# A change to a kernel

A Trainium2 kernel in raw Bass. Each change is traced through the code before it is run; then its result is given, and at the end why.

## The inputs

From the reference program:

~~~python
D_MODEL = 1024
BATCH = 1
SEQ = 1024
DEPTH = 1
MLA_HEADS = 8
Q_LORA_RANK = 256
KV_LORA_RANK = 128
QK_NOPE_DIM = 64
QK_ROPE_DIM = 32
V_HEAD_DIM = 64
ROPE_THETA = 10000.0
Q_BLOCK = 128
SSM_GROUP = 16
SSM_GROUPS = 32
SSM_WIDTH = SSM_GROUP * SSM_GROUPS
SSM_STATE = 64
DT_MIN = 0.001
DT_MAX = 0.1
D_FF = 2816
FFN_RES = 0.5
EPS = 1e-6
N_BRANCH = 2
MAX_POS_OFFSET = 4096
OFF_CQ = 0
OFF_CKV = OFF_CQ + Q_LORA_RANK
OFF_KR = OFF_CKV + KV_LORA_RANK
OFF_U = OFF_KR + QK_ROPE_DIM
OFF_GA = OFF_U + SSM_WIDTH
OFF_GS = OFF_GA + D_MODEL
IN_PROJ = OFF_GS + D_MODEL
kernel_name = "hybrid_mla_s5_macaron_encoder"
~~~

The reference program's inputs, by name, type and shape:

~~~text
x: float32 [1, 1024, 1024]
positions: int32 [1, 1024]
ffn1_norm: float32 [1, 1024]
ffn1_w_gate: float32 [1, 1024, 2816]
ffn1_w_up: float32 [1, 1024, 2816]
ffn1_w_down: float32 [1, 2816, 1024]
mix_norm: float32 [1, 1024]
w_in: float32 [1, 1024, 2976]
q_norm: float32 [1, 256]
w_uq: float32 [1, 256, 768]
kv_norm: float32 [1, 128]
w_ukv: float32 [1, 128, 1024]
w_o_attn: float32 [1, 512, 1024]
ssm_lambda_re: float32 [1, 2, 32, 64]
ssm_lambda_im: float32 [1, 2, 32, 64]
ssm_log_dt: float32 [1, 2, 32]
ssm_b_re: float32 [1, 2, 32, 64, 16]
ssm_b_im: float32 [1, 2, 32, 64, 16]
ssm_c_re: float32 [1, 2, 32, 16, 64]
ssm_c_im: float32 [1, 2, 32, 16, 64]
ssm_d: float32 [1, 512]
w_glu: float32 [1, 512, 1024]
b_glu: float32 [1, 1024]
w_o_ssm: float32 [1, 512, 1024]
w_out: float32 [1, 1024, 1024]
ffn2_norm: float32 [1, 1024]
ffn2_w_gate: float32 [1, 1024, 2816]
ffn2_w_up: float32 [1, 1024, 2816]
ffn2_w_down: float32 [1, 2816, 1024]
final_norm: float32 [1024]
~~~

## The kernel

This version passes the check below. Parts that the changes do not touch are left out, as marked.

~~~python
import math
from contextlib import ExitStack
import numpy as np
import concourse.bass as bass
from concourse import mybir
F32 = mybir.dt.float32
F32R = mybir.dt.float32r
I32 = mybir.dt.int32
ALU = mybir.AluOpType
ACT = mybir.ActivationFunctionType
AX = mybir.AxisListType
def two_pi_parts():
# ... lines 13 to 24 left out
HALF = 512
# ... lines 26 to 58 left out
def newton(link, var, root, out, tmp):
    dve = link.eng
    link(dve.reciprocal(out, root))
    link(dve.tensor_tensor(tmp, out, out, ALU.mult))
    link(dve.tensor_tensor(tmp, tmp, var, ALU.mult))
    link(dve.tensor_scalar(tmp, tmp, -0.5, 1.5, ALU.mult, ALU.add))
    link(dve.tensor_tensor(out, out, tmp, ALU.mult))
def whole_turns(link, ang, turns, scale, quarter):
    dve = link.eng
    link(dve.tensor_scalar(turns, ang, scale, quarter, ALU.mult, ALU.add))
    link(dve.tensor_scalar(turns, turns, ROUND, None, ALU.add))
    link(dve.tensor_scalar(turns, turns, ROUND, None, ALU.subtract))
def take_off_turns(link, ang, turns, shift):
    dve = link.eng
    for part in TWO_PI_PARTS:
        link(dve.scalar_tensor_tensor(out=ang, in0=turns, scalar=-part, in1=ang, op0=ALU.mult, op1=ALU.add))
    link(dve.tensor_scalar(ang, ang, shift, None, ALU.add))
    link(dve.tensor_scalar(ang, ang, PI_DOWN, -PI_DOWN, ALU.min, ALU.max))
class ColumnProduct:
# ... lines 78 to 80 left out
        self.K, self.S = w.shape[0] // P, S
# ... lines 82 to 117 left out
    def product(self, pe, n, ready=None):
# ... lines 119 to 121 left out
        for k in range(self.K):
            if ready:
                ready(k)
            for half in range(2):
                sl = slice(half * HALF, (half + 1) * HALF)
# ... lines 127 to 129 left out
class RowProduct:
# ... lines 131 to 147 left out
        for at, cols in parts:
            sp.dma_start(self.raw[n % 2][:, at:at + cols.stop - cols.start], w[k * P:(k + 1) * P, cols]).then_inc(self.raw_in[n % 2], 16)
    def arrived(self, n):
        units = self.units()
        return sum(16 * len(self.jobs[units[i][0]][1]) for i in range(n % 2, n + 1, 2))
# ... lines 153 to 187 left out
    def wait_bank(self, eng, j, m):
        if m < ST - 1:
            eng.wait_ge(self.mm_done, j * (ST - 1) + m + 1)
        else:
            eng.wait_ge(self.k_done, sum(1 for u in self.units() if u[0] <= j))
class Norm:
# ... lines 194 to 196 left out
        self.gain, self.rows, self.ident = gain, rows, ident
# ... lines 198 to 208 left out
    def act(self, act):
        rest = slice(0, ST - self.AHEAD)
# ... lines 211 to 220 left out
    def dve_rows(self, dve, i):
# ... lines 222 to 224 left out
        dve.scalar_tensor_tensor(out=self.xn[:, n % 2, :], in0=self.rows[:, m, :], scalar=self.stat[:, 3, m:m + 1],
                                 in1=self.gb[:], op0=ALU.mult, op1=ALU.mult).then_inc(self.s_xn, 1)
# ... lines 227 to 237 left out
    def dve(self, dve):
        st, rest = self.stat, slice(0, ST - self.AHEAD)
# ... lines 240 to 242 left out
        dve.tensor_scalar(st[:, 1, rest], st[:, 0, rest], 1.0 / D, EPS, ALU.mult, ALU.add).then_inc(self.s_var, 1)
# ... lines 244 to 267 left out
class Rstd:
    def __init__(self, stat, s_var, s_sqrt, s_link):
        self.stat, self.s_var, self.s_sqrt, self.s_link = stat, s_var, s_sqrt, s_link
    def var(self, dve, g, sl):
        dve.tensor_scalar(self.stat[:, 1, sl], self.stat[:, 0, sl], 1.0 / D, EPS, ALU.mult, ALU.add).then_inc(self.s_var, 1)
# ... lines 273 to 284 left out
QR, KVR, NOPE, ROPE, VH, HEADS = 256, 128, 64, 32, 64, 8
# ... lines 286 to 292 left out
class Tables:
    CHUNK_AT, CHUNKS, PAIR = 35, 16, 2
    def __init__(self, nc, ctx, w, psum, ident, ring_at, tail_at, E_dram, C_dram, kern_dram, lam8_dram):
        sem = semaphores(nc, ctx, "tb")
        at = lambda n, s, where: nc.alloc_sbuf_tensor_at(f"tb_{n}", s, F32, offset=where)
        KB = 1024
# ... lines 299 to 328 left out
    def sync(self, sp):
# ... lines 330 to 332 left out
        for d in range(2):
            h = slice(64 * d, 64 * d + 64)
# ... lines 335 to 342 left out
    def sync_chunk(self, sp, ch):
        s, g = self.s, slice(self.PAIR * ch, self.PAIR * (ch + 1))
# ... lines 345 to 423 left out
    def vector(self, dve):
        s, sc, pw, lam = self.s, self.sc, self.pw, self.lam
        link = Chain(dve, s["dve"])
        mul = lambda o, a, b: link(dve.tensor_tensor(o, a, b, ALU.mult))
# ... lines 428 to 504 left out
        link(dve.tensor_scalar(lam8[:, 1, 1], pw[:, T, 1], -1.0, None, ALU.mult))
        F_, B_ = slice(0, 64), slice(64, 128)
# ... lines 507 to 515 left out
        for ch in range(self.CHUNKS):
            yield from self.until("dve", self.CHUNK_AT + 7 * ch + 8)
            g = slice(self.PAIR * ch, self.PAIR * (ch + 1))
# ... lines 519 to 523 left out
    def gpsimd(self, pool, ch):
        s, g = self.s, slice(self.PAIR * ch, self.PAIR * (ch + 1))
# ... lines 526 to 531 left out
        def outer(o, p0, v0, p1, v1, op, done, i):
            pool.tensor_tensor(o, power(p0), chan(v0), ALU.mult).then_inc(s["free"], 1)
# ... lines 534 to 539 left out
            pool.tensor_tensor(self.tmp[:], power(p1), chan(v1), ALU.mult).then_inc(s["free"], 1)
# ... lines 541 to 564 left out
def ffn_map(base):
    KB = 1024
# ... lines 567 to 571 left out
def ffn_phase(nc, tag, gain, w_gate, w_up, w_down, rows, ident, psum, hidden, residual, x=None, finish=None, tables=None, ahead=0, following=None, loaded=None):
    with Phase(nc) as ctx:
        sb = lambda n, s, d=F32: ctx.enter_context(nc.sbuf_tensor(f"{tag}_{n}", s, d))
        sem = semaphores(nc, ctx, tag)
        KB = 1024
        where, total = ffn_map(-(-nc.sbuf_base // 32) * 32)
        sb("space", [P, total // 4])
        at = lambda n, s, d, region, off=0: nc.alloc_sbuf_tensor_at(f"{tag}_{n}", s, d, offset=where[region] + off)
# ... lines 580 to 583 left out
        S = at("S", [P, 4, KH, P], F32, "S")
# ... lines 585 to 596 left out
        left, right = slice(0, HALF), slice(HALF, D)
# ... lines 598 to 613 left out
        s_sum, s_hi, s_lo, s_mm = map(sem, ("sum", "hi", "lo", "mm"))
# ... lines 615 to 624 left out
        FGROUPS = (slice(0, 4), slice(4, 6), slice(6, 8))
# ... lines 626 to 631 left out
        tile = lambda m: slice(m % QUAD * P, (m % QUAD + 1) * P)
# ... lines 633 to 735 left out
        def _(act):
# ... lines 737 to 742 left out
            def squares(i):
                square(2 * i)
                square(2 * i + 1)
                norm.root(act, i - ahead // 2, slice(2 * i, 2 * i + 2))
# ... lines 747 to 759 left out
            def high(n, q):
                j = n % 2
                src = (raw[j][:, 0:4, 0:P], S[:, 1], raw[j][:, 4:8, 0:P], S[:, 2], S[:, 0], raw[j][:, 4:8, P:], S[:, 3])[q]
                summed = (0, 2, 0, 3, 1, 0, 4)[q]
# ... lines 764 to 767 left out
                if summed:
                    act.wait_ge(s_sum, 4 * n + summed)
# ... lines 770 to 870 left out
        def _(dve):
            def rstd(i):
                norm.inverse(dve, i - ahead // 2, slice(2 * i, 2 * i + 2))
            def variance(i):
                dve.wait_ge(s_sq, 2 * i + 2 - ahead)
                norm.var(dve, i - ahead // 2, slice(2 * i, 2 * i + 2))
            def scaled(m):
                if m == 0:
                    dve.wait_ge(s_gain, 16)
                if x is None:
                    dve.wait_ge(s_kept[m], 16)
                dve.scalar_tensor_tensor(out=rows[:, m, :], in0=rows[:, m, :], scalar=stat[:, 3, m:m + 1],
                                         in1=gb[:], op0=ALU.mult, op1=ALU.mult).then_inc(s_xn, 1)
            def normalised(i):
                variance(i)
                rstd(i)
                scaled(2 * i)
                scaled(2 * i + 1)
# ... lines 889 to 934 left out
            def matrix(n):
# ... lines 936 to 938 left out
                for q in range(PRODUCTS):
# ... lines 940 to 943 left out
                    if q == 2 and j:
# ... lines 945 to 947 left out
                        dve.tensor_tensor(h[:, 0], bank(a), g[:, 0], ALU.mult).then_inc(s_h11, 1)
# ... lines 949 to 969 left out
                if j:
                    dve.wait_ge(s_grest, p + 1)
                    dve.wait_ge(s_c12, n + 1)
                    dve.tensor_tensor(h[:, 1:4], h[:, 1:4], g[:, 1:4], ALU.mult).then_inc(s_h, 1)
# ... lines 974 to 979 left out
            def into(out, src, done, round_, i):
                if round_:
                    dve.wait_ge(done, (round_ - 1) * QUAD + i + 1)
                dve.scalar_tensor_tensor(out=out, in0=src, scalar=0.5, in1=out, op0=ALU.mult, op1=ALU.add).then_inc(done, 1)
# ... lines 984 to 1005 left out
            def spread(i):
# ... lines 1007 to 1021 left out
            def final_row(i):
# ... lines 1023 to 1025 left out
                dve.scalar_tensor_tensor(out=rows[:, m, :], in0=rows[:, m, :], scalar=stat[:, 3, i:i + 1], in1=fgain[:],
                                         op0=ALU.mult, op1=ALU.mult).then_inc(s_y, 1)
# ... lines 1028 to 1042 left out
            for v in range(UNITS):
# ... lines 1044 to 1058 left out
                if q == 5 and 4 <= k < 8:
                    spread(k - 4)
# ... lines 1061 to 1082 left out
        def _(pool):
# ... lines 1084 to 1095 left out
            def sums(n, part=slice(0, 4)):
# ... lines 1097 to 1220 left out
def project_phase(nc, w, rows, ident, psum, nT_hi, nT_lo, u, kept, latent_rows, trig_rows, E_dram):
    with Phase(nc) as ctx:
# ... lines 1223 to 1227 left out
        latent = [(0, slice(0, OFF_U)), (OFF_U, slice(OFF_KR + half, OFF_U)), (OFF_U + half, slice(OFF_KR, OFF_KR + half))]
        def lhs(j, k, m):
            sl = slice(m * P, (m + 1) * P) if j == 0 else slice(m, SEQ, T)
            return nT_hi[:, k, sl], nT_lo[:, k, sl]
        rp = RowProduct(nc, ctx, "rp", [(w_in, latent, ZW), (w_in, [(0, slice(OFF_U, OFF_GA))], WIDTH)], lhs, psum)
        pos, ang, turns, cst = sb("pos", [P, SEQ], I32), sb("ang", [P, SEQ]), sb("turns", [P, SEQ]), sb("cst", [P, 4])
        gz, zstat = sb("gz", [P, QR + KVR]), sb("zstat", [P, 5, 2, ST])
        Rp, parts = slice(64, 128), (slice(0, QR), slice(QR, QR + KVR))
# ... lines 1236 to 1294 left out
        def _(dve):
            norm.dve(dve)
            link = Chain(dve, s_zlink)
            for n in range(NU):
                rp.low(dve, n)
                if n == 1:
# ... lines 1301 to 1303 left out
                    link(dve.tensor_scalar(ang[Rp], ang[Rp], cst[Rp, 0:1], None, ALU.mult))
# ... lines 1305 to 1309 left out
                if n == KT + 5:
                    dve.wait_ge(s_zsq, 2 * ST)
                    for i, part in enumerate(parts):
                        dve.tensor_scalar(zstat[:, 1, i], zstat[:, 0, i], 1.0 / (part.stop - part.start), EPS, ALU.mult, ALU.add).then_inc(s_zvar, 1)
# ... lines 1314 to 1318 left out
                if n >= KT + 6:
                    for m in range(ST // 2 * (n - KT - 6), ST // 2 * (n - KT - 5)):
                        for i, part in enumerate(parts):
                            dve.scalar_tensor_tensor(out=zrow[:, m, part], in0=zrow[:, m, part], scalar=zstat[:, 3, i, m:m + 1], in1=gz[:, part],
                                                     op0=ALU.mult, op1=ALU.mult).then_inc(s_zrow, 1)
# ... lines 1324 to 1366 left out
def ssm_phase(nc, w, rows, rows_at, ident, psum, nT_hi, nT_lo, u, gates, kern_dram, C_dram, lam8_dram):
    with Phase(nc) as ctx:
# ... lines 1369 to 1380 left out
        names = "lam d m c ut utc ud within wadd e ec zero mul sum scan fw bw y ysum gelu".split()
# ... lines 1382 to 1485 left out
        def _(pool):
            pool.wait_ge(s["d"], 16)
            for q in range(NQ):
# ... lines 1489 to 1491 left out
                g = slice(4 * q, 4 * q + 4)
                pool.tensor_tensor(u[:, g], u[:, g], Db[:, g].unsqueeze(2).broadcast_to([P, 4, T, SG]), ALU.mult).then_inc(s["ud"], 1)
# ... lines 1494 to 1496 left out
        def _(dve):
# ... lines 1498 to 1501 left out
            for q in range(NQ):
                g = slice(4 * q, 4 * q + 4)
# ... lines 1504 to 1508 left out
            for n in range(CH - 1):
                now = H[:, n:n + 1].rearrange("p a r g -> p a (r g)").broadcast_to([P, 2, 2 * GROUPS])
                dve.wait_ge(s["scan"], n + 1)
                dve.tensor_tensor(prod[:].rearrange("p c r g -> p c (r g)"), now, lam8[:].rearrange("p c r g -> p c (r g)"), ALU.mult).then_inc(s["mul"], 1)
                dve.wait_ge(s["mul"], n + 1)
                dve.tensor_tensor(H[:, n + 1], H[:, n + 1], prod[:, 0], ALU.add).then_inc(s["sum"], 1)
                dve.wait_ge(s["sum"], n + 1)
# ... lines 1516 to 1536 left out
def mixer_phase(nc, w, ident, psum, y, y_at, gates, partial, rows_at, latent_rows, trig_rows, aT_hi, aT_lo, woa):
    with Phase(nc) as ctx:
        sem = semaphores(nc, ctx, "mx")
        KB = 1024
        KD, HALF_R, LAG, SLOTS_P, PARTS = NOPE + ROPE, ROPE // 2, 2, 3, 2
        PROJECT_AT, QUERIES_AT = (0, 1, 4, 5), (2, 3)
        C, S, Rp = slice(64, 96), slice(96, 128), slice(64, 128)
        ctx.enter_context(nc.sbuf_tensor("mx_space", [P, ((MIXER_KB - 16) * KB + 64) // 4], F32))
        here = lambda n, sh, where, d=F32: nc.alloc_sbuf_tensor_at(f"mx_{n}", sh, d, offset=y_at + where)
        at = lambda n, sh, d, where: nc.alloc_sbuf_tensor_at(f"mx_{n}", sh, d, offset=rows_at + where)
        KT_hi, KT_lo = here("KT_hi", [P, 2, SEQ], 0, F32R), here("KT_lo", [P, 2, SEQ], 8 * KB, F32R)
        QT_hi, QT_lo = here("QT_hi", [P, 2, SEQ], 16 * KB, F32R), here("QT_lo", [P, 2, SEQ], 24 * KB, F32R)
        inv = here("inv", [P, 4, VH], 32 * KB)
        nmx, tot, recip = here("nmx", [P, SLOTS_P], 33 * KB), here("tot", [P, 2, 4], 33 * KB + 32), here("recip", [P, 2, 4], 33 * KB + 64)
        V = here("V", [P, HEADS, ST, 2 * VH], 34 * KB, F32R)
# ... lines 1552 to 1556 left out
        spread, scale = here("spread", [VH, HALF], 138 * KB), here("scale", [VH, HALF], 140 * KB)
# ... lines 1558 to 1561 left out
        att = at("att", [P, 2, HALF], F32, 24 * KB)
# ... lines 1563 to 1577 left out
        names = ("trig wv_in wv_hi wv_lo lt l_hi l_lo rot0 kr kr_hi kr_lo v_mm v_hi v_lo raw_in w_hi w_lo proj proj_act proj_dve rot q_sum q_hi q_lo "
                 "scores nmx exp recip inv inv_t scale tr tr_hi tr_lo pv spread sum av av_hi av_lo").split()
# ... lines 1580 to 1582 left out
        v_cols = w_ukv.rearrange("k (h c) -> k h c", h=HEADS)[:, :, NOPE:NOPE + VH]
        hs = lambda x: slice(x * HALF, (x + 1) * HALF)
        tile = lambda m: slice(m * P, (m + 1) * P)
        two = lambda ap: ap.rearrange("p (a b) -> p a b", a=2)
# ... lines 1587 to 1594 left out
        inv_out = psum[0:VH, 7, :]
# ... lines 1596 to 1607 left out
        def values_after(g):
            J, part = (g - 4 - LAG) // 4, (g - LAG) % 4
            return (J, part) if g >= 4 + LAG and part < 2 else None
        block = ctx.enter_context(nc.Block())
        @block.sync
        def _(sp):
            def load(n):
# ... lines 1615 to 1621 left out
                sp.dma_start(raw[:, 2 * P:], w_ukv[:, n * (NOPE + VH):n * (NOPE + VH) + NOPE]).then_inc(s["raw_in"], 16)
# ... lines 1623 to 1651 left out
        def _(pe):
            def project(n, x):
# ... lines 1654 to 1663 left out
                elif n:
                    pe.wait_ge(s["proj_act"], job)
                    pe.wait_ge(s["proj_dve"], job)
                    if n >= 2 and x in (0, 2):
                        pe.wait_ge(s["scale"], 2 * n - 3 + x // 2)
# ... lines 1669 to 1674 left out
            def scores(g):
                h, qt = g // ST, g % ST
                par = h % 2
                if qt == 0:
                    pe.wait_ge(s["q_lo"], h * 2 + 2)
# ... lines 1680 to 1707 left out
            def values(J, part):
                if part == 0:
                    pe.wait_ge(s["tr_lo"], (4 * J + 4) * PARTS)
                    if J:
                        pe.wait_ge(s["sum"], J)
# ... lines 1713 to 1750 left out
            for g in range(G + LAG + 2):
# ... lines 1752 to 1758 left out
                if values_after(g):
                    values(*values_after(g))
                    if values_after(g)[1] == 0:
                        inverses(values_after(g)[0])
# ... lines 1763 to 1765 left out
        def _(act):
# ... lines 1767 to 1771 left out
            def project(n, x):
                bank = job_bank(n, x)
                act.wait_ge(s["proj"], n * JOBS + x + 1)
                if x < 2:
                    if n:
                        act.wait_ge(s["q_lo"], (n - 1) * 2 + x + 1)
# ... lines 1778 to 1804 left out
            def scaled(J):
                act.wait_ge(s["inv_t"], J + 1)
                if J:
                    act.wait_ge(s["av"], J)
                act.copy(scale[:], inv_out).then_inc(s["scale"], 1)
            def spread_out(J):
                act.wait_ge(s["pv"], J + 1)
                if J:
                    act.wait_ge(s["av"], J)
                act.copy(spread[:], pv_out[VH:2 * VH]).then_inc(s["spread"], 1)
            def attended(J):
                h = J // 2
                rows = slice(h % 2 * VH, (h % 2 + 1) * VH)
                act.wait_ge(s["av"], J + 1)
                if J == 0:
                    for i in range(2):
                        act.wait_ge(s_o[i], 16 * KT // 2)
                act.copy(aT_hi[rows, h // 2, hs(J % 2)], att[rows, J % 2, :]).then_inc(s["av_hi"], 1)
# ... lines 1823 to 1826 left out
            def value(m):
                act.wait_ge(s["v_mm"], m + 1)
                act.copy(V[:, :, m, 0:VH], v_bank(m).rearrange("p (h v) -> p h v", h=HEADS)).then_inc(s["v_hi"], 1)
# ... lines 1830 to 1834 left out
            act.wait_ge(s["wv_in"], 16)
            act.copy(wv_hi[:], wv_raw[:]).then_inc(s["wv_hi"], 1)
            split(0)
            act.wait_ge(s_b, 16)
            for b in range(NB):
                if b == NB - 1:
                    for n in range(3):
                        wos.high(act, n)
                act.wait_ge(glu.mm_done, 2 * b + 1)
                if b:
                    act.wait_ge(glu.read[1], b)
                act.activation(two(sig[:]), glu.ps[0], ACT.Sigmoid, bias=bias[:, NB + b:NB + b + 1]).then_inc(glu.read[0], 1)
                glu.high(act, 2 * b + 3)
                act.wait_ge(glu.read[1], b + 1)
                act.copy(sT_hi[:, b, :], val[:, b % 2, :]).then_inc(s_vhi, 1)
                glu.high(act, 2 * b + 4)
                latent(2 * b)
                latent(2 * b + 1)
            for x in range(JOBS):
                project(0, x)
            for n in range(KT):
                wos.high(act, n + 3)
                if n == 1:
                    act.wait_ge(s["kr"], 2)
                    for par in range(2):
                        act.copy(KT_hi[C, par, :], krT[C, :]).then_inc(s["kr_hi"], 1)
                    for x in range(2):
                        queries(0, x)
                value(n)
            split(1)
            for g in range(G + LAG + 4):
                h, qt = g // ST, g % ST
                if 1 <= g <= G:
                    exponential(g - 1)
                if LAG <= g < G + LAG:
                    turned(g - LAG, 0)
                if g and values_after(g - 1):
                    if values_after(g - 1)[1] == 0:
                        scaled(values_after(g - 1)[0])
                    else:
                        spread_out(values_after(g - 1)[0])
                if LAG <= g < G + LAG and PARTS == 2:
                    turned(g - LAG, 1)
                if g < G and job_after(g):
                    project(*job_after(g))
                if h + 1 < HEADS and qt in QUERIES_AT:
                    queries(h + 1, QUERIES_AT.index(qt))
                if g >= 2 and values_after(g - 2) and values_after(g - 2)[1] == 1:
                    attended(values_after(g - 2)[0])
                if qt == 7 and h + 2 < HEADS:
                    split(h + 2)
                if h == HEADS - 1 and 1 <= qt <= 3:
                    woa.high(act, qt - 1)
        @block.vector
        def _(dve):
            def split(n):
                dve.wait_ge(s["w_hi"], n + 1)
                dve.tensor_tensor(w_lo[:], raw[:], w_hi[:].bitcast(F32), ALU.subtract).then_inc(s["w_lo"], 1)
            def project(n, x):
                bank = job_bank(n, x)
                dve.wait_ge(s["proj"], n * JOBS + x + 1)
                dve.wait_ge(s["proj_act"], n * JOBS + x + 1)
                if x < 2:
                    if n:
                        dve.wait_ge(s["q_lo"], (n - 1) * 2 + x + 1)
                    dve.scalar_tensor_tensor(out=rot[C, x, :], in0=bank[S], scalar=SCALE, in1=trig[S, hs(x)], op0=ALU.mult, op1=ALU.mult).then_inc(s["rot"], 1)
                    dve.scalar_tensor_tensor(out=qf[C, x, :], in0=bank[C], scalar=SCALE, in1=trig[C, hs(x)], op0=ALU.mult, op1=ALU.mult).then_inc(s["proj_dve"], 1)
                else:
                    dve.tensor_tensor(KT_lo[0:NOPE, n % 2, hs(x - 2)], bank[0:NOPE], KT_hi[0:NOPE, n % 2, hs(x - 2)].bitcast(F32), ALU.subtract).then_inc(s["proj_dve"], 1)
            def maximum(g):
                sl = g % SLOTS_P
                dve.wait_ge(s["scores"], g + 1)
                if g >= SLOTS_P:
                    dve.wait_ge(s["exp"], g - SLOTS_P + 1)
                dve.tensor_reduce(nmx[:, sl:sl + 1], psum[:, 2 * (g % 2):2 * (g % 2) + 2, :], AX.XY, ALU.max, negate=True).then_inc(s["nmx"], 1)
            def inverse(J):
                dve.wait_ge(s["exp"], 4 * J + 4)
                if J >= 2:
                    dve.wait_ge(s["inv"], J - 1)
                dve.reciprocal(recip[:, J % 2], tot[:, J % 2]).then_inc(s["recip"], 1)
# ... lines 1915 to 1930 stand in the diff
            def value(m):
                dve.wait_ge(s["v_hi"], m + 1)
                dve.tensor_tensor(V[:, :, m, VH:2 * VH], v_bank(m).rearrange("p (h v) -> p h v", h=HEADS), V[:, :, m, 0:VH].bitcast(F32), ALU.subtract).then_inc(s["v_lo"], 1)
            for n in range(NT):
                dve.wait_ge(s_hi, n + 1)
                dve.tensor_tensor(dest(yT_lo, n // 2, n % 2), bank(n), dest(yT_hi, n // 2, n % 2).bitcast(F32), ALU.subtract).then_inc(s_lo, 1)
                if n >= 3 and n < 6:
                    glu.low(dve, n - 3)
            dve.wait_ge(s["wv_hi"], 1)
            dve.tensor_tensor(wv_lo[:], wv_raw[:], wv_hi[:].bitcast(F32), ALU.subtract).then_inc(s["wv_lo"], 1)
            split(0)
            dve.wait_ge(s_b, 16)
            for b in range(NB):
                if b == NB - 1:
                    for n in range(3):
                        wos.low(dve, n)
                dve.wait_ge(glu.mm_done, 2 * b + 2)
                dve.wait_ge(glu.read[0], b + 1)
                if b >= 2:
                    dve.wait_ge(s_vlo, b - 1)
                dve.scalar_tensor_tensor(out=two(val[:, b % 2, :]), in0=glu.ps[1], scalar=bias[:, b:b + 1], in1=two(sig[:]),
                                         op0=ALU.add, op1=ALU.mult).then_inc(glu.read[1], 1)
                glu.low(dve, 2 * b + 3)
                dve.wait_ge(s_vhi, b + 1)
                dve.tensor_tensor(sT_lo[:, b, :], val[:, b % 2, :], sT_hi[:, b, :].bitcast(F32), ALU.subtract).then_inc(s_vlo, 1)
                glu.low(dve, 2 * b + 4)
                latent(2 * b)
                latent(2 * b + 1)
            dve.wait_ge(s["trig"], 16)
            for x in range(2):
                project(0, x)
            for half in range(2):
                dve.tensor_tensor(other[C, hs(half)], krT[S, hs(half)], trig[S, hs(half)], ALU.mult).then_inc(s["rot0"], 1)
                dve.tensor_tensor(krT[C, hs(half)], krT[C, hs(half)], trig[C, hs(half)], ALU.mult).then_inc(s["rot0"], 1)
                dve.wait_ge(s["rot0"], 2 * half + 2)
                dve.tensor_tensor(krT[C, hs(half)], krT[C, hs(half)], other[C, hs(half)], ALU.add).then_inc(s["kr"], 1)
            for x in range(2, JOBS):
                project(0, x)
            for n in range(KT):
                dve.wait_ge(wos.mm_done, n + 1)
                dve.wait_ge(s_g[n % 2], 16 * (n // 2 + 1))
                if n >= 2:
                    dve.wait_ge(s_o[n % 2], 16 * (n // 2))
                dve.tensor_tensor(two(out[:, n % 2, :]), wos.ps[n % 2], two(gate[:, n % 2, :]), ALU.mult).then_inc(wos.read[n % 2], 1)
                wos.low(dve, n + 3)
                value(n)
                if n == 1:
                    for par in range(2):
                        dve.wait_ge(s["kr_hi"], par + 1)
                        dve.tensor_tensor(KT_lo[C, par, :], krT[C, :], KT_hi[C, par, :].bitcast(F32), ALU.subtract).then_inc(s["kr_lo"], 1)
            split(1)
            for g in range(G + LAG + 3):
                h, qt = g // ST, g % ST
                if g >= 5 and g % 4 == 1 and g // 4 - 1 < NJ:
                    inverse(g // 4 - 1)
                if LAG <= g < G + LAG:
                    turned(g - LAG, 0)
                if g < G:
                    maximum(g)
# ... lines 1990 to 1996 stand in the diff
                    split(h + 2)
                if h == HEADS - 1 and 2 <= qt <= 4:
                    woa.low(dve, qt - 2)
        @block.gpsimd
        def _(pool):
            def queries(n, x):
                if n * 2 + x:
                    pool.wait_ge(s["q_lo"], n * 2 + x)
                if n >= 2 and x == 0:
                    pool.wait_ge(s["inv"], 2 * n - 2)
                    pool.wait_ge(s["av_lo"], attended_by(n))
                pool.wait_ge(s["rot"], n * 2 + x + 1)
                pool.wait_ge(s["proj_dve"], n * JOBS + x + 1)
                pool.tensor_tensor(qf[C, x, :], qf[C, x, :], rot[C, x, :], ALU.add).then_inc(s["q_sum"], 1)
                pool.wait_ge(s["q_hi"], n * 2 + x + 1)
                pool.tensor_tensor(QT_lo[0:KD, n % 2, hs(x)], qf[0:KD, x, :], QT_hi[0:KD, n % 2, hs(x)].bitcast(F32), ALU.subtract).then_inc(s["q_lo"], 1)
# ... lines 2013 to 2018 stand in the diff
                pool.wait_ge(s["q_lo"], asked)
                pool.wait_ge(s["inv"], min(J + 2, NJ))
                if J:
                    pool.wait_ge(s["av_lo"], J)
                pool.wait_ge(s["av_hi"], J + 1)
# ... lines 2024 to 2031 stand in the diff
                pool.tensor_copy(inv[:], recip[:, J % 2].unsqueeze(2).broadcast_to([P, 4, VH])).then_inc(s["inv"], 1)
            asked = 2
            for x in range(2):
                queries(0, x)
            for g in range(G + LAG + 4):
                h, qt = g // ST, g % ST
                if h + 1 < HEADS and qt in QUERIES_AT:
                    queries(h + 1, QUERIES_AT.index(qt))
# ... lines 2040 to 2045 stand in the diff
    with Phase(nc) as ctx:
        ctx.taken += held.taken
        sb, sem = tools(nc, ctx, "mg")
        next_raw, gb = loaded
        mT_hi, mT_lo = sb("mT_hi", [P, KT, SEQ], F32R), sb("mT_lo", [P, KT, SEQ], F32R)
        sb("woa_space", [P, 21 * 1024 // 4])
        gate, part, val = sb("gate", [P, 2, SEQ]), sb("part", [P, 2, SEQ]), sb("val", [P, 2, SEQ])
        w_out = w["w_out"][0]
        wo_raw, wo_hi, wo_lo = sb("wo_raw", [P, 2, D]), sb("wo_hi", [P, 2, D], F32R), sb("wo_lo", [P, 2, D], F32R)
        dump, stat = sb("dump", [P, D]), sb("stat", [P, 5, QUAD])
        weights = [a.rearrange("(k p) f -> p k f", p=P) for a in (w["ffn2_w_gate"][0], w["ffn2_w_up"][0])]
        s_next = sem("next")
        s_wo, s_wo_hi, s_wo_lo = [sem("wo0"), sem("wo1")], sem("wo_hi"), sem("wo_lo")
        s_unit, s_tile, s_add, s_gain, s_sq, s_xn = map(sem, ("unit", "tile", "add", "gain", "sq", "xn"))
        s_store = [sem(f"store{i}") for i in range(QUAD)]
        norm = Rstd(stat, sem("var"), sem("sqrt"), sem("link"))
        s_g, s_p = [sem("g0"), sem("g1")], [sem("p0"), sem("p1")]
        s_sum, s_hi, s_lo, s_kept = sem("sum"), sem("hi"), sem("lo"), sem("kept")
        NU = 2 * KT
        two = lambda ap: ap.rearrange("p (a b) -> p a b", a=2)
        block = ctx.enter_context(nc.Block())
        def load(sp, u):
            if u >= 2:
                sp.wait_ge(s_wo_lo, u - 1)
            sp.dma_start(wo_raw[:, u % 2, :], w_out[u % KT * P:(u % KT + 1) * P, :]).then_inc(s_wo[u % 2], 16)
        def high(act, u):
            act.wait_ge(s_wo[u % 2], 16 * (u // 2 + 1))
            if u >= 2:
                act.wait_ge(s_unit, u - 1)
            act.copy(wo_hi[:, u % 2, :], wo_raw[:, u % 2, :]).then_inc(s_wo_hi, 1)
        def low(dve, u):
            dve.wait_ge(s_wo_hi, u + 1)
            dve.tensor_tensor(wo_lo[:, u % 2, :], wo_raw[:, u % 2, :], wo_hi[:, u % 2, :].bitcast(F32), ALU.subtract).then_inc(s_wo_lo, 1)
        def add(dve, share, i):
            m = share * QUAD + i
            if i < QUAD - 1:
                dve.wait_ge(s_tile, share * (QUAD - 1) + i + 1)
            else:
                dve.wait_ge(s_unit, (share + 1) * KT)
            dve.tensor_tensor(two(rows[:, m, :]), psum[:, bank(i, 0):bank(i, 0) + 2, :], two(rows[:, m, :]), ALU.add).then_inc(s_add, 1)
        def bank(i, half):
            return 2 * ((i + 2) % QUAD) + half
        @block.sync
        def _(sp):
            for n in range(KT):
                if n >= 2:
                    sp.wait_ge(s_sum, n - 1)
                sp.dma_start(gate[:, n % 2, :], gates[n * P:(n + 1) * P, :]).then_inc(s_g[n % 2], 16)
                sp.dma_start(part[:, n % 2, :], partial[n * P:(n + 1) * P, :]).then_inc(s_p[n % 2], 16)
                woa.load(sp, n + AHEAD)
                if n == 1:
                    sp.dma_start(rows[:], kept.rearrange("(m p) d -> p m d", p=P)).then_inc(s_kept, 16)
                if n == 3:
                    load(sp, 0)
                    load(sp, 1)
            for u in range(2, NU):
                load(sp, u)
                if u == 2:
                    sp.wait_ge(woa.mm_done, KT)
                    sp.dma_start(gb[:], gain.rearrange("(a d) -> a d", a=1).broadcast_to([P, D])).then_inc(s_gain, 16)
                if 3 <= u < 7:
                    j, t = (u - 3) // 2, (u - 3) % 2
                    sp.dma_start(next_raw[j][:, :, t * P:(t + 1) * P], weights[j][:, :, t * PAIRS * P:t * PAIRS * P + P]).then_inc(s_next, 16)
                if u == KT + 3:
                    for i in range(QUAD):
                        sp.wait_ge(s_add, i + 1)
                        sp.dma_start(kept[i * P:(i + 1) * P, :], rows[:, i, :]).then_inc(s_store[i], 16)
            sp.wait_ge(s_next, 64)
        @block.scalar
        def _(act):
            for n in range(KT):
                woa.high(act, n + AHEAD)
                act.wait_ge(s_sum, n + 1)
                act.copy(mT_hi[:, n, :], val[:, n % 2, :]).then_inc(s_hi, 1)
                if n in (KT - 3, KT - 2):
                    high(act, n - KT + 3)
            for u in range(2, NU):
                high(act, u)
                if u in (KT + 3, KT + 4):
                    i = u - KT - 3
# ... lines 2126 to 2130 left out
                if u in (KT + 5, KT + 6):
                    i = u - KT - 5
                    norm.root(act, i, slice(2 * i, 2 * i + 2))
        @block.vector
        def _(dve):
# ... lines 2136 to 2138 left out
            for n in range(KT):
# ... lines 2140 to 2143 left out
                dve.tensor_tensor(two(val[:, n % 2, :]), woa.ps[n % 2], two(gate[:, n % 2, :]), ALU.mult).then_inc(woa.read[n % 2], 1)
# ... lines 2145 to 2153 left out
            for u in range(2, NU):
# ... lines 2155 to 2159 left out
                if u in (KT + 5, KT + 6):
                    i = u - KT - 5
                    norm.inverse(dve, i, slice(2 * i, 2 * i + 2))
                    dve.wait_ge(s_gain, 16)
                    for m in (2 * i, 2 * i + 1):
                        dve.wait_ge(s_store[m], 16)
                        dve.scalar_tensor_tensor(out=rows[:, m, :], in0=rows[:, m, :], scalar=stat[:, 3, m:m + 1],
                                                 in1=gb[:], op0=ALU.mult, op1=ALU.mult).then_inc(s_xn, 1)
                if u in (KT + 4, KT + 5):
                    i = u - KT - 4
                    dve.wait_ge(s_sq, 2 * i + 2)
                    norm.var(dve, i, slice(2 * i, 2 * i + 2))
# ... lines 2172 to 2174 left out
        def _(pe):
            for n in range(KT):
                woa.product(pe, n)
            for u in range(NU):
# ... lines 2179 to 2182 left out
                for i in range(QUAD):
# ... lines 2184 to 2188 left out
                    for half in range(2):
                        sl = slice(half * HALF, (half + 1) * HALF)
# ... lines 2191 to 2208 left out
        rows = ctx.enter_context(nc.sbuf_tensor("rows", [P, ST, D], F32))
# ... lines 2210 to 2236 left out
    half, at = ROPE // 2, P - 2 * ROPE
# ... lines 2238 to 2256 left out
~~~

## The check

Each version is built for the chip and then run in the instruction-level simulator with its race detector on. The run must end, and the outputs must be finite and agree with the reference within bounds. A version can fail by a data race, a semaphore race, a deadlock, NaN or inf, wrong values, a read of memory that it has not written, or a refusal by the build. The simulator fills memory that was never written with NaN and refuses most reads of bytes that still belong to an earlier tile.

## Change 1, to the kernel above

~~~diff
--- before.py
+++ after.py
@@ -1915,16 +1915,9 @@
             def turned(g, x):
                 dve.wait_ge(s["tr_hi"], g * PARTS + x + 1)
                 dve.tensor_tensor(pt(PT_lo, g, x), turned_bank(x), pt(PT_hi, g, x).bitcast(F32), ALU.subtract).then_inc(s["tr_lo"], 1)
-            def attended(J):
-                h = J // 2
-                rows = slice(h % 2 * VH, (h % 2 + 1) * VH)
+            def summed(J):
                 dve.wait_ge(s["spread"], J + 1)
                 dve.tensor_tensor(spread[:], pv_out[0:VH], spread[:], ALU.add).then_inc(s["sum"], 1)
-                dve.wait_ge(s["scale"], J + 1)
-                if J >= 2:
-                    dve.wait_ge(s["av_lo"], J - 1)
-                dve.wait_ge(s["sum"], J + 1)
-                dve.tensor_tensor(att[rows, J % 2, :], spread[:], scale[:], ALU.mult).then_inc(s["av"], 1)
             def latent(m):
                 dve.wait_ge(s["l_hi"], m + 1)
                 dve.tensor_tensor(lT_lo[:, :, tile(m)], latent_bank(m), lT_hi[:, :, tile(m)].bitcast(F32), ALU.subtract).then_inc(s["l_lo"], 1)
@@ -1990,7 +1983,7 @@
                 if LAG <= g < G + LAG and PARTS == 2:
                     turned(g - LAG, 1)
                 if g and values_after(g - 1) and values_after(g - 1)[1] == 1:
-                    attended(values_after(g - 1)[0])
+                    summed(values_after(g - 1)[0])
                 if g < G and job_after(g):
                     project(*job_after(g))
                 if qt == 7 and h + 2 < HEADS:
@@ -2013,6 +2006,15 @@
             def attended_by(n):
                 at = (n - 1) * ST + QUERIES_AT[0]
                 return sum(1 for g in range(at - 1) if values_after(g) and values_after(g)[1] == 1)
+            def scaled(J, asked):
+                h = J // 2
+                rows = slice(h % 2 * VH, (h % 2 + 1) * VH)
+                pool.wait_ge(s["q_lo"], asked)
+                if J:
+                    pool.wait_ge(s["av_lo"], J)
+                pool.wait_ge(s["sum"], J + 1)
+                pool.wait_ge(s["scale"], J + 1)
+                pool.tensor_tensor(att[rows, J % 2, :], spread[:], scale[:], ALU.mult).then_inc(s["av"], 1)
             def attended(J, asked):
                 h = J // 2
                 rows = slice(h % 2 * VH, (h % 2 + 1) * VH)
@@ -2024,8 +2026,8 @@
                 pool.tensor_tensor(aT_lo[rows, h // 2, hs(J % 2)], att[rows, J % 2, :], aT_hi[rows, h // 2, hs(J % 2)].bitcast(F32), ALU.subtract).then_inc(s["av_lo"], 1)
             def inverse(J, asked):
                 pool.wait_ge(s["q_lo"], asked)
-                if J > 1:
-                    pool.wait_ge(s["av_lo"], J - 1)
+                if J:
+                    pool.wait_ge(s["av"], J)
                 pool.wait_ge(s["recip"], J + 1)
                 if J:
                     pool.wait_ge(s["inv_t"], J)
@@ -2040,6 +2042,8 @@
                     asked += 1
                 if g >= 5 and g % 4 == 1 and g // 4 - 1 < NJ:
                     inverse(g // 4 - 1, asked)
+                if g and values_after(g - 1) and values_after(g - 1)[1] == 1:
+                    scaled(values_after(g - 1)[0], asked)
                 if g >= 2 and values_after(g - 2) and values_after(g - 2)[1] == 1:
                     attended(values_after(g - 2)[0], asked)
 def merge_phase(nc, w, psum, rows, kept, woa, held, loaded, gates, partial, gain):
~~~

### Trace

1. The hunks in order.
- Hunk 1, DVE: `attended(J)` becomes `summed(J)`. The `spread` sum stays; the waits on `scale`, `av_lo` and `sum` and the write of `att` go.
- Hunk 2, DVE loop: the call is renamed at the same trip.
- Hunk 3, Pool: new `scaled(J, asked)` reads `spread` and `scale`, writes `att[rows, J % 2]` and increments `av`.
- Hunk 4, Pool `inverse`: the wait `av_lo >= J - 1` for J > 1 becomes `av >= J` for J > 0.
- Hunk 5, Pool loop: `scaled` is called between `inverse` and `attended`.

2. Trip numbers. With 8 heads and 8 query tiles, G is taken as 64 and NJ as 16; LAG is 2. `values_after(g)` gives (J, 0) at g = 4J+6 and (J, 1) at g = 4J+7.
- PE: `values(J,0)` and `inverses(J)` at 4J+6, `values(J,1)` at 4J+7.
- ACT: `scaled(J)` at 4J+7, `spread_out(J)` at 4J+8, `attended(J)` at 4J+9.
- DVE: reciprocal J at 4J+5, `summed(J)` at 4J+8.
- Pool: `inverse(J)` at 4J+5, `scaled(J)` at 4J+8, `attended(J)` at 4J+9; at trip 4J+9 `inverse(J+1)` stands before `attended(J)`.
The last J is 15: `summed` at 68 (DVE range ends at 68), `scaled` at 68 and both `attended` at 69 (ACT and Pool ranges end at 69). All sixteen calls happen.

3. Legality of hunk 3. Are all operands reachable by Pool? `spread` and `scale` are SBUF tensors from `here`; `att` is SBUF from `at`. The PSUM reads, `pv_out` and `inv_out`, stay on DVE and ACT. The Trainium skill (GPSIMD reference) bars this engine from PSUM, and no PSUM operand was moved. Both inputs start at partition 0 with 64 partitions and 512 columns, as does the output slice for even `h`.
For odd h the output starts at partition 64 while the inputs start at 0. The same offset existed on DVE. The GPSIMD page describes each core working on its own 16 partitions and gives no rule about differing start partitions for a plain `tensor_tensor`. No printed line shows such an offset on Pool, so this remains a residual risk rather than a found fault.

4. Read after write in `scaled(J)`. `spread` is last written by `dve.tensor_tensor(spread[:], pv_out[0:VH], spread[:], ALU.add).then_inc(s["sum"], 1)`; Pool waits `sum >= J+1`. `scale` is written by `act.copy(scale[:], inv_out)`, and Pool waits `scale >= J+1`. For J = 0 these are sum 1 and scale 1. Both reads close on the producer's completion.

5. Can the next round overwrite an operand while Pool reads it? ACT's `scaled(J)` and `spread_out(J)` both wait `av >= J`, which is now the completion of Pool's `scaled(J-1)`. DVE's in-place sum for J follows `spread >= J+1`, hence also that `av`. Example J = 1: ACT rewrites `scale` and `spread` only after av reaches 1. Nothing overlaps.

6. Write of `att`, two slots. `scaled(2)` writes slot 0, rows 64 on not being relevant since h = 1 selects rows 64–127; `scaled(4)` returns to rows 0–63 of slot 0. That last sentence needs exactness: J = 0 and 1 use rows 0–63, J = 2 and 3 use rows 64–127. Whatever the rows, `scaled(J)` waits `av_lo >= J`, so Pool's `attended(J-1)` has finished, and that one waited `av_hi >= J`, so ACT's copy has finished too. The old wait was `av_lo >= J-1`; the new one is stronger. Readers of the new data: ACT waits `av >= J+1`; Pool's `attended` waits `av_hi >= J+1`, which follows av. Consecutive Pool instructions are no barrier between cores by the skill, and here the chain av → av_hi stands between writer and reader.

7. Hunk 4. Does `inverse(J)` lose an ordering? At trip 4J+5 the preceding Pool step is `scaled(J-1)` at 4J+4. `av >= J` means it finished; it had itself waited `av_lo >= J-1`. The old condition is therefore implied. The overwrite of `inv` still waits `inv_t >= J`. J = 1 now waits av 1, supplied at trip 8, before trip 9.

8. Could Pool block itself? `attended(J)` waits `inv >= min(J+2, NJ)`: for J = 0, inv 2 comes from `inverse(1)`, earlier in trip 9. `inverse(1)` needs `av` 1 from trip 8. `scaled(1)` at 12 needs `av_lo` 1 from trip 9. Last: `scaled(15)` at 68 needs `av_lo` 15 from `attended(14)` at 65; `attended(15)` needs inv 16 from trip 65. No backward reference.

9. Cycle across engines? `scaled(J)` needs DVE trip 4J+8, ACT trips 4J+7 and 4J+8, and PE trips 4J+6 and 4J+7. PE needs queries for head h at trip 8h; Pool issues the second half at trip 8h-5. Pool's last `scaled` before that is J = 2h-4 at trip 8h-8, whose PE work ended at 8h-9. DVE and ACT `project` for the following head wait directly, of Pool's work, only for earlier queries. The new wait in `inverse(J)` needs DVE's trip 4J+4, and `recip` from trip 4J+5 was already needed, so it adds no later DVE dependency. ACT's `av >= J` at trip 4J+7 needs Pool's trip 4J+4. Middle trip J = 7: Pool 36 needs DVE 36 and ACT 36; none of these needs Pool past 33. No cycle appears.

10. Semaphores. `av` is incremented only by Pool in the printed lines, and successive increments are separated by `av_lo`. `sum` remains DVE only: `summed(J)` follows spread, which follows `av >= J`, which follows `sum >= J`. Each wait has one meaning.

11. Removed DVE waits. Does a later DVE write lean on them? `inverse` has its own `inv >= J-1`; `project` has `proj`, `proj_act` and `q_lo`; `turned` has `tr_hi`; `split` has `w_hi`. `pv_out` is protected by PE's `sum >= J`, which still counts the DVE read. PE's reuse of bank 7 in `project` waits for `scale`, the ACT read, untouched. ACT knowledge of DVE progress, once carried by av from DVE, still travels sum → av. The wait lines inside the omitted ACT `exponential` and `turned` are unprinted, but this chain preserves what av implied.

12. Queries. For n >= 2 at trip 8h+2, `attended_by(n)` is 2h-1, the count through `attended(2h-2)` at trip 8h+1; `inv >= 2h` matches `inverse(2h-1)` at 8h+1. The new `scaled(2h-2)` at trip 8h is covered by that `av_lo`. First write of `att` over any earlier tenant of the region follows DVE's `sum` 1 and ACT's `scale` 1, so DVE's former ordering is inherited.

13. Weighing. No race, lost increment or cycle was found. The riskiest new access is Pool's read of `spread` and `scale`, closed by `pool.wait_ge(s["sum"], J + 1)` and `pool.wait_ge(s["scale"], J + 1)`, with reuse closed by ACT's `av >= J`. The partition offset on Pool is the remaining doubt. The forecast is a pass.

Verdict before the run: it passes the check (chance of passing: 87 in 100).

### Result

The version passed the check. It also gave the right result on a Trainium2 chip.

## Why change 1 passed

A near version failed with a data race:

~~~text
RaceCondition: Serialization hazard (Pool instruction with Q7 core 0 writing SBUF partitions 64-79 then Pool instruction with Q7 core 4 writing SBUF partitions 64-79): the earlier instruction is Pool instruction #348 and engine Pool is only synchronized with Pool instructions through #347 when the current instruction issues; two Q7 cores both reading, or both writing, the same 16 SBUF partitions at the same time can corrupt data and hang the Pool engine (seen on trn2 hardware). Make the Pool engine wait for the earlier instruction's completion before it issues the current one.
Earlier instruction:
[cut]
~~~

From that version to this one:

~~~diff
--- before.py
+++ after.py
@@ -2011,6 +2011,6 @@
                 rows = slice(h % 2 * VH, (h % 2 + 1) * VH)
                 pool.wait_ge(s["q_lo"], asked)
-                if J >= 2:
-                    pool.wait_ge(s["av_lo"], J - 1)
+                if J:
+                    pool.wait_ge(s["av_lo"], J)
                 pool.wait_ge(s["sum"], J + 1)
                 pool.wait_ge(s["scale"], J + 1)
@@ -2027,6 +2027,6 @@
             def inverse(J, asked):
                 pool.wait_ge(s["q_lo"], asked)
-                if J > 1:
-                    pool.wait_ge(s["av_lo"], J - 1)
+                if J:
+                    pool.wait_ge(s["av"], J)
                 pool.wait_ge(s["recip"], J + 1)
                 if J:
~~~

The fragile place is Pool's `inverse`, which follows the moved product. For odd `h`, `scaled` writes `att[rows, J % 2]` from partition 64, so Q7 core 0 writes 64-79. `inverse` copies into `inv[:]` over all 128 partitions from 0, so core 4 writes 64-79. The rule is the message's: two Q7 cores writing the same 16 partitions need a completion wait between them. The Trainium skill (GPSIMD reference) adds that consecutive Pool instructions are no barrier between cores.

In the near version `inverse(J)` waited, besides `q_lo`, `recip` and `inv_t`, only for `av_lo >= J - 1`, which is `attended(J-2)`. The product just before it, `scaled(J-1)`, was uncovered. The message says "only synchronized with Pool instructions through #347" while #348 is in flight. This fits likely `attended(1)`, `scaled(2)`, then `inverse(3)`; the message, cut short, does not name them.

Now `pool.wait_ge(s["av"], J)` covers `scaled(J-1)`. That product's own tightened `pool.wait_ge(s["av_lo"], J)` covers `attended(J-2)`, which `inverse` no longer awaits directly. Only one of the two edits applied: not run. Before the change, DVE wrote `att`, and the old `av_lo` wait covered the Pool `attended` before `inverse`.

The trace in hindsight. Step 7 decided it: `av >= J` completes `scaled(J-1)`, whose own wait implies the old `av_lo` condition. It checked this as inherited ordering and did not see which hazard it prevents: core 0 and core 4 on partitions 64-79. Step 6 cited the Pool barrier warning only for `att`.

Step 9's "none of these needs Pool past 33" is not supported: ACT reaches trip 36 after `queries` at trip 35, whose left-out body likely waits for Pool's `q_sum` of that trip. Pool 35 still precedes Pool 36, so no cycle follows. Its projection claim and step 11's bank 7 claim also rest on left-out lines.

The run settles step 3's doubt: output at 64 with inputs at 0 passed the check and gave the right result on chip.

To carry over. When a product with output starting at partition 64 moves to Pool, map Q7 cores from each operand's start partition and check that the next Pool instruction in which another core writes the 16 partitions it writes, or reads the 16 partitions it reads, waits for its completion.
